# A change to a kernel

A Trainium2 kernel in raw Bass. Each change is traced through the code before it is run; then its result is given, and at the end why.

## The inputs

From the reference program:

~~~python
D_MODEL = 1024
BATCH = 1
SEQ = 1024
DEPTH = 1
CHUNK = 64
D_MIX = D_MODEL
D_A = D_MIX // 2
H_A = 4
C_A = D_A // H_A
MIX_BLOCK = 128
D_B = D_MIX - D_A
HEAD_DIM = 64
H_B = D_B // HEAD_DIM
KV_B = 2
GQA = H_B // KV_B
WINDOW = 128
WIN_CHUNKS = WINDOW // CHUNK
N_BUCKETS = 32
MAX_DISTANCE = 128
IN_WIDTH = 2 * D_A + D_B + 2 * KV_B * HEAD_DIM
D_FF = -(-8 * D_MODEL // (3 * 256)) * 256
EPS = 1e-6
NEG = -1e30
kernel_name = "hybrid_sgu_swa_sink_t5_trunk"
_drawn_inputs = setup_inputs
def setup_inputs(seed: int = 0) -> dict:
    key = jax.random.key(seed)
    ks = jax.random.split(key, 18)
    f32 = jnp.float32
    nrm = lambda k, shape, s: jax.random.normal(k, shape, f32) * s
    return {
        "x": nrm(ks[0], (BATCH, SEQ, D_MODEL), 1.0),
        "mix_norm_g": 1.0 + nrm(ks[1], (DEPTH, D_MODEL), 0.05),
        "w_in": nrm(ks[2], (DEPTH, D_MODEL, IN_WIDTH), D_MODEL ** -0.5),
        "sgu_ln_g": 1.0 + nrm(ks[3], (DEPTH, D_A), 0.05),
        "sgu_ln_b": nrm(ks[4], (DEPTH, D_A), 0.02),
        "sgu_w": nrm(ks[5], (DEPTH, H_A, MIX_BLOCK, MIX_BLOCK), MIX_BLOCK ** -0.5),
        "sgu_b": 1.0 + nrm(ks[6], (DEPTH, H_A, MIX_BLOCK), 0.1),
        "sinks": nrm(ks[7], (DEPTH, H_B), 0.5),
        "rel_bias": nrm(ks[8], (N_BUCKETS, H_B), 0.5),
        "group_norm_g": 1.0 + nrm(ks[9], (DEPTH, D_MIX), 0.05),
        "w_out": nrm(ks[10], (DEPTH, D_MIX, D_MODEL), D_MIX ** -0.5),
        "ffn_norm_g": 1.0 + nrm(ks[11], (DEPTH, D_MODEL), 0.05),
        "w_gate": nrm(ks[12], (DEPTH, D_MODEL, D_FF), D_MODEL ** -0.5),
        "w_up": nrm(ks[13], (DEPTH, D_MODEL, D_FF), D_MODEL ** -0.5),
        "w_down": nrm(ks[14], (DEPTH, D_FF, D_MODEL), D_FF ** -0.5),
        "final_norm_g": 1.0 + nrm(ks[15], (D_MODEL,), 0.05),
    }
def setup_inputs(seed=0):
    import zlib
    import numpy as np
    out = dict(_drawn_inputs(seed))
    spreads = {}
    factors = {'sgu_ln_g': 11.454, 'sgu_ln_b': 27.865, 'sinks': 46.696, 'sgu_b': 3.105}
    for name, (base, spread) in spreads.items():
        noise = np.random.default_rng([zlib.crc32(name.encode()), seed]).standard_normal(out[name].shape)
        drawn = base * np.exp(spread * noise) if base else spread * noise
        out[name] = __import__('jax').numpy.asarray(drawn.astype(out[name].dtype))
    for name, factor in factors.items():
        out[name] = (out[name] * factor).astype(out[name].dtype)
    return out
~~~

## The kernel

This version passes the check below. Parts that the changes do not touch are left out, as marked.

~~~python
import concourse.bass as bass
from concourse import mybir
from contextlib import ExitStack
def bucket_runs(chunk, window, n_buckets, max_distance):
    nb = n_buckets // 2
    exact = nb // 2
    assert max_distance == exact * 2 ** ((nb - exact) // 2)
    def bucket(rel):
        n = abs(rel)
        far = n if n < exact else min(exact + (n * n // (exact * exact)).bit_length() - 1, nb - 1)
        return (nb if rel > 0 else 0) + far
    runs = []
    for at, rel in enumerate(range(1 - window, chunk)):
        if runs and runs[-1][0] == bucket(rel):
            runs[-1][2] = at + 1
# ... lines 16 to 22 stand in the diff
    P = 128
    ROWS, D = x.shape
    T = ROWS // P
    K = D // P
    DA = sgu_ln_g.shape[0]
    HA = sgu_w.shape[0]
    NBUCK, HB = rel_bias.shape
    DH = (D - DA) // HB
    KV = 2
    G = HB // KV
    CH = 64
    NCH = ROWS // CH
    WIN = 2 * CH
    KW = CH + P
# ... lines 37 to 40 left out
    SCALE = DH ** -0.5
    C = 512
    HT = T // 2
    assert T == 8 and K == 8 and HA == 4 and G == 4 and D == 2 * C and DA == C
    BASE = -(-(nc.sbuf_usable_end - nc.sbuf_bytes_remaining) // 64) * 64
    def at(name, kb, shape, dtype=F32):
        n = 4
        for s in shape[1:]:
            n *= s
        offset = BASE + int(kb * 1024)
        assert offset + n <= nc.sbuf_usable_end, name
# ... lines 52 to 61 stand in the diff
    w_lo = [at(f"w_lo{s}", 132 + 8 * s, [P, K, P], F32R) for s in range(4)]
# ... lines 63 to 74 stand in the diff
    sgu_wT, Bc = at("sgu_wT", 202, [P, HA, P]), at("Bc", 204, [P, HA, P])
    NV = K + 2 * HA
    vecs, ones = at("vecs", 206, [NV, P]), at("ones", 206.5, [P, P])
    qT = [at("qT0", 168, [P, NCH // 2, G, CH]), at("qT1", 0, [P, NCH // 2, G, CH])]
    V2 = at("V2", 176, [P, NCH, KV, DH])
# ... lines 80 to 87 left out
    woB_raw = [at(f"woB_raw{j}", 144 + 4 * j, [P, D]) for j in range(4)]
# ... lines 89 to 101 left out
    COMBO_HI.update(B11=B11[:, :, 0], B21=B21[:, :, 0])
    COMBO_LO.update(B11=B11[:, :, 1], B21=B21[:, :, 1])
# ... lines 104 to 115 left out
    WQ = C // 2
# ... lines 117 to 133 left out
    gains = cols(NV)
    grp_g, ln_g, ln_b = gains[:, 0:K], gains[:, K:K + HA], gains[:, K + HA:NV]
    ssq_x, ms_x, rstd_x = cols(T), cols(T), cols(T)
    st_v, mv_v, ms_v, rstd_v = cols(6), cols(2 * T), cols(T), cols(T)
    ssq_ya, ssqA, msA, rA = cols(HA * T), cols(T), cols(T), cols(T)
    ssqB, msB, rB = cols(T), cols(T), cols(T)
    sinks_rep, neg_sink = cols(HB), cols(HB)
    smax, neg_m, sink_d, den, sink_e, den_all, rden = (cols(HB) for _ in range(7))
    minus_half, mix_g = cols(T), cols(K)
# ... lines 143 to 146 left out
    bias_dram = nc.dram_tensor("bias_by_offset", [CH, HB, KW], F32, kind="Internal")
    x2_dram = nc.dram_tensor("x2_rows", [T, P, D], F32, kind="Internal")
# ... lines 149 to 154 stand in the diff
    w_up_k = w_up.rearrange("(k p) n -> p k n", p=P)
# ... lines 156 to 158 left out
    ITEMS = ["k", "v", "u0", "u1", "u2", "u3", "A0", "A1", "A2", "q0", "A3", "q1", "q2", "q3"]
    SLOT = {"k": 0, "v": 1, "u0": 2, "u1": 3, "u2": 0, "u3": 1, "q0": 2, "q1": 3, "q2": 0, "q3": 1}
    UNITS = [(c, h) for c in ("k", "v", "u0", "u1", "u2", "u3") for h in range(2)]
    UNITS += [(f"q{t}", h) for h in range(2) for t in range(G)]
    FREE = {"u2": 2, "u3": 4, "q0": 6, "q1": 8, "q2": 10, "q3": 12}
    NI, NU0, NQ0, NQ1 = len(ITEMS), 4, 12, 16
# ... lines 165 to 167 left out
    ROWS_OF = {"P1": "B11", "P2": "B21", "P3": "B22", "P4": "T4", "P5": "T1", "P6": "T2", "P7": "T3"}
# ... lines 169 to 183 left out
    DOWN_BANK.update(P6=DOWN_BANK["P1"], P7=DOWN_BANK["P1"], P4=DOWN_BANK["P1"], P5=DOWN_BANK["P2"], P3=DOWN_BANK["P2"])
    DOWN_A = {"P1": "A11", "P2": "A12", "P3": "S4", "P4": "A22", "P5": "S1", "P6": "S2", "P7": "S3"}
    DOWN_T = {"P5": 1, "P6": 3, "P7": 0, "P4": 2}
# ... lines 187 to 195 left out
    def split_at(i, p, m):
# ... lines 197 to 226 stand in the diff
            sem(n) for n in ("logits_done", "s_added", "s_max", "negm_ready", "sinkd_ready", "p_ready", "sinke_ready",
                             "den_ready", "rden_ready", "pn_ready"))
# ... lines 229 to 235 stand in the diff
        out_done, out_added, x2_sq, ms2_ready, rstd2_ready, x2n_ready, h2_T, h2_ready = (
            sem(n) for n in ("out_done", "out_added", "x2_sq", "ms2_ready", "rstd2_ready", "x2n_ready", "h2_T",
# ... lines 238 to 250 left out
        x2n_half = sem("x2n_half")
        ssq_ready, fin_mse, fin_rstd, fin_ready, stored = (sem(n) for n in ("ssq_ready", "fin_mse", "fin_rstd", "fin_ready", "stored"))
        block = ctx.enter_context(nc.Block())
# ... lines 254 to 262 stand in the diff
                    sp.wait_ge(item_split, n - 1)
                if c[0] == "A":
                    m = int(c[1])
                    sp.dma_start(raw[n % 2][:], w_out[m * P:(m + 1) * P, :]).then_inc(raw_in[n % 2], 16)
                else:
                    col = COL[c] if c in COL else (0 if c[0] == "u" else 2 * DA) + int(c[1]) * P
                    if c[0] == "q":
                        src = [w_in_k[:, :, 2 * DA + g * G * DH + int(c[1]) * DH:2 * DA + g * G * DH + (int(c[1]) + 1) * DH] for g in range(KV)]
                        dst = raw[n % 2][:].rearrange("p (k g d) -> p k g d", k=K, g=KV)
                        for g in range(KV):
# ... lines 273 to 288 stand in the diff
            sp.dma_start(vecs[K:K + HA, :], sgu_ln_g.rearrange("(k p) -> k p", p=P)).then_inc(setup_in, 16)
            sp.dma_start(vecs[K + HA:NV, :], sgu_ln_b.rearrange("(k p) -> k p", p=P)).then_inc(setup_in, 16)
# ... lines 291 to 304 stand in the diff
            sp.wait_ge(ya_ready, 2 * HA)
            sp.wait_ge(bias_out, 16)
            for t2 in range(2):
# ... lines 308 to 313 left out
            sp.wait_ge(unit_done, NQ1)
            sp.dma_start(xr[2][:], xt[2]).then_inc(xr_in[2], 16)
            sp.wait_ge(unit_done, NQ1 + 2)
# ... lines 317 to 323 stand in the diff
                if extra:
                    sp.dma_start(A11x[m][:], src).then_inc(A12_in[m], 16)
                elif block == "A11":
# ... lines 327 to 479 left out
        def _(pool):
# ... lines 481 to 483 left out
            nc.gpsimd.affine_select(out=ident[:], in_=ident[:], compare_op=ALU.not_equal, fill=1.0, base=0,
                                    pattern=[[-1, P]], channel_multiplier=1).then_inc(ident_ready, 1)
            def root(src, ms, dst, n, mse, done, value):
# ... lines 487 to 520 stand in the diff
                sub = nc.gpsimd.tensor_tensor
# ... lines 522 to 605 left out
        def _(pe):
            mm = nc.tensor.matmul
            def split_mm(dst, lhs, rhs, start, stop, onto=False):
# ... lines 609 to 668 stand in the diff
                    last = split_mm(ps[:, j % 2, :], (w_hi[s][:, k], w_lo[s][:, k]), (hT_hi[half][:, k], hT_lo[half][:, k]), k == 0, k == K - 1)
                last.then_inc(unit_done, 1)
            def spatial(m):
                h, half = m // 2, m % 2
                pe.wait_ge(vn_ready, T)
                if m >= 2:
                    pe.wait_ge(ya_mixed, m - 1)
# ... lines 676 to 682 stand in the diff
                if m >= 2:
                    pe.wait_ge(ya_squared, m - 1)
                for t in range(HT):
# ... lines 686 to 701 stand in the diff
                if m:
                    ya_rows(m - 1)
            unit(NQ0)
# ... lines 705 to 902 left out
        @block.scalar
# ... lines 904 to 930 stand in the diff
                ARRIVED[n % 2] += 32 if c[0] == "q" else 16
                act_e.wait_ge(raw_in[n % 2], ARRIVED[n % 2])
                if c[0] == "A":
                    m = int(c[1])
                    if m == 0:
                        act_e.wait_ge(va_done, T)
                        act_e.wait_ge(gains_ready, 1)
                    actv(woA_hi[:, m, :], raw[n % 2][:], ACT.Copy, scale=grp_g[:, m:m + 1]).then_inc(item_hi, 1)
                else:
                    if c in FREE:
                        act_e.wait_ge(unit_done, FREE[c])
                    if c in ("u0", "u1"):
                        act_e.wait_ge(wv_split, K)
# ... lines 944 to 992 stand in the diff
                if m == 0:
# ... lines 994 to 1022 stand in the diff
                    for ci in range(2):
# ... lines 1024 to 1037 left out
            def yb_to_sbuf(r):
# ... lines 1039 to 1047 left out
                actv(yb[r % 2][:, 0], yb_raw[:], ACT.Copy).then_inc(yb_hi_ready, 1)
            def yb_square(r):
# ... lines 1050 to 1056 stand in the diff
            def x2_square(r):
# ... lines 1058 to 1061 left out
            def h2_split(r, kh):
                flat = "p k n -> p (k n)"
                act_e.wait_ge(h2_T, 2 * r + kh + 1)
                src = ps[:, H2_BANK[r, kh], :]
# ... lines 1066 to 1081 left out
            def weight_hi(i, p, m):
# ... lines 1083 to 1092 left out
                else:
                    act_e.wait_ge(w_summed, summed_at(i, {"P5": "S1", "P6": "S2", "P7": "S3", "P3": "S4"}[p], m))
                    if i == 0 and p == "P3":
# ... lines 1096 to 1108 stand in the diff
                pass
# ... lines 1110 to 1277 left out
        @block.vector
# ... lines 1279 to 1305 stand in the diff
                if c[0] == "A":
                    m = int(c[1])
                    stt(woA_lo[:, m, :], raw[n % 2][:], grp_g[:, m:m + 1], woA_hi[:, m, :].bitcast(F32), ALU.mult, ALU.subtract).then_inc(item_split, 1)
                else:
                    s = SLOT[c]
# ... lines 1311 to 1363 stand in the diff
                if m == 0:
                    dve.wait_ge(Bc_ready, 1)
# ... lines 1366 to 1406 stand in the diff
                    dve.wait_ge(sinks_ready, 1)
# ... lines 1408 to 1498 left out
            def weight_lo(i, p, m):
# ... lines 1500 to 1508 left out
                src = A22s[m] if p == "P4" else w_r[p, m]
# ... lines 1510 to 1516 stand in the diff
            add_out(0, 0)
# ... lines 1518 to 1673 left out
            for n in range(HT):
                add_product(len(PR) - 1, n)
# ... lines 1676 to 1682 stand in the diff
    import concourse.bacc as _bacc
    from concourse import mybir as _mybir
# ... lines 1685 to 1693 stand in the diff
    shape = arrays["in_x"].shape
    out = nc.dram_tensor("out_0", shape, _mybir.dt.float32, kind="ExternalOutput").ap()
# ... lines 1696 to 1698 left out
~~~

## The check

Each version is built for the chip and then run in the instruction-level simulator with its race detector on. The run must end, and the outputs must be finite and agree with the reference within bounds. A version can fail by a data race, a semaphore race, a deadlock, NaN or inf, wrong values, a read of memory that it has not written, or a refusal by the build. The simulator fills memory that was never written with NaN and refuses most reads of bytes that still belong to an earlier tile.

## Change 1, to the kernel above

~~~diff
--- before.py
+++ after.py
@@ -16,7 +16,7 @@
         else:
             runs.append([bucket(rel), at, at + 1])
     return runs
-def hybrid_trunk_layer(nc, x, mix_norm_g, w_in, sgu_ln_g, sgu_ln_b, sgu_w, sgu_b, sinks, rel_bias,
+def hybrid_trunk_layer(nc, x, xT, mix_gT, w_in, sgu_ln_g, sgu_ln_b, sgu_w, sgu_b, sinks, rel_bias,
                        group_norm_g, w_out, ffn_norm_g, w_gate, w_up, w_down, final_norm_g, out):
     F32, F32R = mybir.dt.float32, mybir.dt.float32r
     ALU, ACT, AX = mybir.AluOpType, mybir.ActivationFunctionType, mybir.AxisListType
@@ -52,10 +52,10 @@
         return nc.alloc_sbuf_tensor_at(name, shape, dtype, offset=offset)
     hT_hi = [at(f"hT_hi{h}", 32 * h, [P, K, C], F32R) for h in range(2)]
     hT_lo = [at(f"hT_lo{h}", 32 * h + 16, [P, K, C], F32R) for h in range(2)]
+    hT_raw = [at(f"hT_raw{h}", 32 * h + 16, [P, K, C]) for h in range(2)]
     wv_hi, wv_lo = at("wv_hi", 64, [P, K, C], F32R), at("wv_lo", 80, [P, K, C], F32R)
-    xs = [at(f"xs{s}", 96 + 4 * s, [P, D]) for s in range(3)]
-    xn = [at(f"xn{s}", 108 + 4 * s, [P, D]) for s in range(2)]
-    v_sb = [at(f"v_sb{s}", 116 + 2 * s, [P, DA]) for s in range(2)]
+    xs = [at(f"xs{s}", 96 + 4 * s, [P, D]) for s in range(4)]
+    v_sb = [at(f"v_sb{s}", 112 + 2 * s, [P, DA]) for s in range(4)]
     by_offset = at("by_offset", 120, [CH, HB, KW])
     rel_rep = at("rel_rep", 126, [CH, NBUCK, HB])
     w_hi = [at(f"w_hi{s}", 128 + 8 * s, [P, K, P], F32R) for s in range(4)]
@@ -63,12 +63,10 @@
     wv_raw = [at(f"wv_raw{j}", 144 + 4 * j, [P, 2, C]) for j in range(4)]
     raw = [at(f"raw{s}", 160 + 4 * s, [P, D]) for s in range(2)]
     vn = at("vn", 168, [P, T, DA])
-    g_rows = at("g_rows", 184, [K, P])
     bsB = at("bsB", 188, [P, HA, P])
     sgu_raw = at("sgu_raw", 190, [P, HA, P])
-    u_sb = at("u_sb", 184, [P, C])
     ya_raw = [at(f"ya_raw{s}", 186 + 2 * s, [P, C]) for s in range(2)]
-    ya_sq = at("ya_sq", 190, [P, HT, P])
+    roots = [at("roots0", 184, [P, C]), at("roots1", 190, [P, C])]
     kT, vT = at("kT", 192, [P, CH + ROWS]), at("vT", 196.25, [P, CH + ROWS])
     ident = at("ident", 200.5, [P, P])
     small = at("small", 201, [P, 256])
@@ -149,6 +147,7 @@
     a_dram = {n: nc.dram_tensor(f"act_{n}", [IT, P, C], F32, kind="Internal") for n in ("A11", "A12", "A22", "S1", "S2", "S3", "S4")}
     wT_dram = nc.dram_tensor("w_down_T", [IT, 4, P, C], F32, kind="Internal")
     xt = x.rearrange("(t p) d -> t p d", p=P)
+    assert tuple(xT.shape) == (2, K, P, C) and tuple(mix_gT.shape) == (P, K)
     ot = out.rearrange("(t p) d -> t p d", p=P)
     w_in_k = w_in.rearrange("(k p) n -> p k n", p=P)
     w_gate_k = w_gate.rearrange("(k p) n -> p k n", p=P)
@@ -197,30 +196,30 @@
         return NP * i + PREP[i].index((p, m)) + 1
     def done_at(i, p, m):
         return NP * i + IDX[p, m] + 1
-    WARM, WARM1 = 10, 14
+    WARM = 24
+    ROOT_BANK, MIX_BANK = (2, 7), (3, 6)
     STORES = [[slice(0, D)]] * (T - 1) + [[slice(0, C), slice(C, D)]]
     with ExitStack() as ctx:
         ps = ctx.enter_context(nc.psum_tensor("ps", [P, 8, C], F32))
         def sem(name):
             return ctx.enter_context(nc.semaphore(name))
         ident_set, ident_ready, consts_ready, zero_ready = (sem(n) for n in ("ident_set", "ident_ready", "consts_ready", "zero_ready"))
-        mixg_T, mixg_ready = sem("mixg_T"), sem("mixg_ready")
         mixg_in, rel_in, setup_in, ffng_in, fin_in = (
             sem(n) for n in ("mixg_in", "rel_in", "setup_in", "ffng_in", "fin_in"))
         bias_out, bias_in, rel_built = sem("bias_out"), sem("bias_in"), sem("rel_built")
         setup_T, gains_ready, wT_copied, wT_ready, rowsum_done, Bc_ready, sinks_ready = (
             sem(n) for n in ("setup_T", "gains_ready", "wT_copied", "wT_ready", "rowsum_done", "Bc_ready", "sinks_ready"))
-        x_in = [sem(f"x_in{s}") for s in range(3)]
-        x_sq, x_mse, x_rstd, xn_ready, hT_T, hT_hi_ready, hT_ready = (
-            sem(n) for n in ("x_sq", "x_mse", "x_rstd", "xn_ready", "hT_T", "hT_hi_ready", "hT_ready"))
-        wv_in = [sem(f"wv_in{j}") for j in range(4)]
+        x_in = [sem(f"x_in{s}") for s in range(4)]
+        x_sq, x_mse, x_rstd, rstd_T, roots_ready, hT_hi_ready, hT_ready = (
+            sem(n) for n in ("x_sq", "x_mse", "x_rstd", "rstd_T", "roots_ready", "hT_hi_ready", "hT_ready"))
+        block_in = [sem(f"block_in{k}") for k in range(K)]
         wv_hi_ready, wv_split = sem("wv_hi_ready"), sem("wv_split")
         va_done, v_ready, v_bn, v_stats, v_mse, v_rstd, vn_ready = (
             sem(n) for n in ("va_done", "v_ready", "v_bn", "v_stats", "v_mse", "v_rstd", "vn_ready"))
         raw_in = [sem(f"raw_in{s}") for s in range(2)]
         item_hi, item_split, unit_done, unit_out = (sem(n) for n in ("item_hi", "item_split", "unit_done", "unit_out"))
-        mix_done, ya_mixed, ya_mul, ya_hi_ready, ya_ready, ya_T, ya_squared, ya_summed, ssqA_ready, msA_ready, rA_ready = (
-            sem(n) for n in ("mix_done", "ya_mixed", "ya_mul", "ya_hi_ready", "ya_ready", "ya_T", "ya_squared", "ya_summed",
+        mix_done, ya_mixed, u_ready, ya_mul, ya_hi_ready, ya_ready, ya_T, ya_squared, ssqA_ready, msA_ready, rA_ready = (
+            sem(n) for n in ("mix_done", "ya_mixed", "u_ready", "ya_mul", "ya_hi_ready", "ya_ready", "ya_T", "ya_squared",
                              "ssqA_ready", "msA_ready", "rA_ready"))
         vwin_T, vwin_ready = sem("vwin_T"), sem("vwin_ready")
         logits_done, s_added, s_max, negm_ready, sinkd_ready, p_ready, sinke_ready, den_ready, rden_ready, pn_ready = (
@@ -229,7 +228,6 @@
         p_T, pT_ready, pv_done, ybraw_ready, yb_hi_ready, yb_ready, yb_T, yb_squared, msB_ready, rB_ready = (
             sem(n) for n in ("p_T", "pT_ready", "pv_done", "ybraw_ready", "yb_hi_ready", "yb_ready", "yb_T", "yb_squared",
                              "msB_ready", "rB_ready"))
-        woB_in = [sem(f"woB_in{j}") for j in range(4)]
         woB_hi_ready, woB_split = sem("woB_hi_ready"), sem("woB_split")
         xr_in = [sem(f"xr_in{s}") for s in range(3)]
         x2_stored = [sem(f"x2_stored{s}") for s in range(3)]
@@ -254,9 +252,11 @@
         @block.sync
         def _(sp):
             def x_load(r):
-                if r >= 3:
-                    sp.wait_ge(xn_ready, r - 2)
-                sp.dma_start(xs[r % 3][:], xt[r]).then_inc(x_in[r % 3], 16)
+                if r >= 4:
+                    sp.wait_ge(x_sq, r - 3)
+                sp.dma_start(xs[r % 4][:], xt[r]).then_inc(x_in[r % 4], 16)
+            def xT_load(h, k):
+                sp.dma_start(hT_raw[h][:, k, :], xT[h, k]).then_inc(block_in[k], 16)
             def item_load(n):
                 c = ITEMS[n]
                 if n >= 2:
@@ -273,16 +273,12 @@
                             sp.dma_start(dst[:, :, g, :], src[g]).then_inc(raw_in[n % 2], 16)
                     else:
                         sp.dma_start(raw[n % 2][:].rearrange("p (k n) -> p k n", k=K), w_in_k[:, :, col:col + P]).then_inc(raw_in[n % 2], 16)
-            x_load(0)
-            sp.dma_start(g_rows[:], mix_norm_g.rearrange("(k p) -> k p", p=P)).then_inc(mixg_in, 16)
-            for j in range(4):
-                sp.dma_start(wv_raw[j][:], w_in_k[:, 2 * j:2 * j + 2, DA:2 * DA]).then_inc(wv_in[j], 16)
-                if j == 1:
-                    x_load(1)
+            sp.dma_start(mix_g, mix_gT).then_inc(mixg_in, 16)
+            for k in range(K):
+                xT_load(0, k)
+                sp.dma_start(wv_raw[k // 2][:, k % 2, :], w_in_k[:, k, DA:2 * DA]).then_inc(block_in[k], 16)
             sp.dma_start(rel_rep[:].rearrange("p b h -> p (b h)"),
                          rel_bias.rearrange("b h -> (b h)").partition_broadcast(CH)).then_inc(rel_in, 16)
-            x_load(2)
-            item_load(0)
             sp.dma_start(vecs[0:HA, :], group_norm_g[0:DA].rearrange("(k p) -> k p", p=P)).then_inc(setup_in, 16)
             sp.dma_start(vecs[HA:K, :].rearrange("t (g d) -> t g d", g=KV),
                          group_norm_g[DA:D].rearrange("(g t d) -> t g d", g=KV, t=G)).then_inc(setup_in, 16)
@@ -291,14 +287,18 @@
             sp.dma_start(sgu_raw[:], sgu_w.rearrange("h p q -> p h q")).then_inc(setup_in, 16)
             sp.dma_start(sinks_rep, sinks.partition_broadcast(P)).then_inc(setup_in, 16)
             sp.dma_start(bsB[:].rearrange("p h n -> p (h n)"), sgu_b.rearrange("h n -> (h n)").partition_broadcast(P)).then_inc(setup_in, 16)
-            x_load(3)
-            item_load(1)
+            for r in range(4):
+                xT_load(1, 2 * r)
+                x_load(r)
+                xT_load(1, 2 * r + 1)
+            item_load(0)
             x_load(4)
             x_load(5)
+            item_load(1)
+            x_load(6)
+            x_load(7)
             item_load(2)
-            x_load(6)
             item_load(3)
-            x_load(7)
             for n in range(4, NI):
                 item_load(n)
             sp.wait_ge(ya_T, 2 * HA)
@@ -317,7 +317,7 @@
             for t in range(G):
                 for g in range(KV):
                     row = DA + (g * G + t) * DH
-                    sp.dma_start(woB_raw[t][g * DH:(g + 1) * DH, :], w_out[row:row + DH, :]).then_inc(woB_in[t], 16)
+                    sp.dma_start(woB_raw[t][g * DH:(g + 1) * DH, :], w_out[row:row + DH, :]).then_inc(block_in[t], 16)
             def weights(i, block, m, extra=False):
                 kh, f = {"A11": (0, 0), "A12": (1, 0), "A21": (0, 1), "A22": (1, 1)}[block]
                 src = w_gu[m][:, 4 * kh:4 * kh + 4, (2 * i + f) * P:(2 * i + f + 1) * P]
@@ -487,34 +487,32 @@
                 nc.gpsimd.tensor_scalar(ms, src, 1.0 / n, EPS, ALU.mult, ALU.add).then_inc(mse, 1)
                 pool.wait_ge(mse, value)
                 nc.gpsimd.tensor_tensor(dst, ms, minus_half[:, 0:dst.shape[1]], ALU.pow).then_inc(done, 1)
-            def x_root(r):
-                pool.wait_ge(x_sq, r + 1)
-                root(ssq_x[:, r:r + 1], ms_x[:, r:r + 1], rstd_x[:, r:r + 1], D, x_mse, x_rstd, r + 1)
+            def x_roots(h):
+                cs = slice(HT * h, HT * h + HT)
+                pool.wait_ge(x_sq, HT * h + HT)
+                root(ssq_x[:, cs], ms_x[:, cs], rstd_x[:, cs], D, x_mse, x_rstd, h + 1)
             def v_root(r):
                 pool.wait_ge(v_stats, r + 1)
                 nc.gpsimd.tensor_scalar(ms_v[:, r:r + 1], mv_v[:, 2 * r + 1:2 * r + 2], EPS, None, ALU.add).then_inc(v_mse, 1)
                 pool.wait_ge(v_mse, r + 1)
                 nc.gpsimd.tensor_tensor(rstd_v[:, r:r + 1], ms_v[:, r:r + 1], minus_half[:, 0:1], ALU.pow).then_inc(v_rstd, 1)
             pool.wait_ge(consts_ready, 1)
-            x_root(0)
             nc.gpsimd.memset(ones[:], 1.0).then_inc(zero_ready, 1)
             nc.gpsimd.memset(kT[:, 0:CH], 0.0).then_inc(zero_ready, 1)
             nc.gpsimd.memset(vT[:, 0:CH], 0.0).then_inc(zero_ready, 1)
-            x_root(1)
-            x_root(2)
             pool.wait_ge(rel_in, 16)
             runs = bucket_runs(CH, WIN, NBUCK, 128)
             for n, (b, lo, hi) in enumerate(runs):
                 last = nc.gpsimd.tensor_copy(by_offset[:, :, lo:hi],
                                              rel_rep[:, b, :].unsqueeze(2).to_broadcast([CH, HB, hi - lo]))
-                if n == len(runs) // 2:
-                    v_root(0)
-                    x_root(3)
+                if n == len(runs) // 3:
+                    x_roots(0)
+                    for r in range(HT):
+                        v_root(r)
             last.then_inc(rel_built, 1)
-            for r in range(1, T):
+            x_roots(1)
+            for r in range(HT, T):
                 v_root(r)
-                if r + 3 < T:
-                    x_root(r + 3)
             pool.wait_ge(ssqA_ready, 1)
             root(ssqA, msA, rA, DA, msA_ready, rA_ready, 1)
             def w_sum(i, n, m):
@@ -609,60 +607,49 @@
                 mm(dst, lhs[0], rhs[0], start=start, stop=False, skip_group_check=onto)
                 mm(dst, lhs[0], rhs[1], start=False, stop=False, skip_group_check=onto)
                 return mm(dst, lhs[1], rhs[0], start=False, stop=stop, skip_group_check=onto)
-            def rows_T(r):
-                pe.wait_ge(xn_ready, r + 1)
-                if r >= 1:
-                    pe.wait_ge(hT_ready, 2 * r)
-                for half in range(2):
-                    for k in range(4):
-                        a = (4 * half + k) * P
-                        last = nc.tensor.transpose(ps[:, 6 + half, k * P:(k + 1) * P], xn[r % 2][:, a:a + P], ident[:])
-                    last.then_inc(hT_T, 1)
-            def gate_rows(r, ks):
-                rows = slice((r % HT) * P, (r % HT + 1) * P)
-                for k in ks:
-                    if k == 0:
-                        pe.wait_ge(hT_ready, 2 * r + 1)
-                        if r >= 2:
-                            pe.wait_ge(v_ready, r - 1)
-                    if k == 4:
-                        pe.wait_ge(hT_ready, 2 * r + 2)
-                    if r == 0:
-                        pe.wait_ge(wv_split, k + 1)
-                    last = split_mm(ps[:, r % 2, :], (hT_hi[r // HT][:, k, rows], hT_lo[r // HT][:, k, rows]),
-                                    (wv_hi[:, k], wv_lo[:, k]), k == 0, k == K - 1)
-                return last
+            def gate_block(h, k):
+                pe.wait_ge(hT_ready, K * h + k + 1)
+                if h == 0:
+                    pe.wait_ge(wv_split, k + 1)
+                for t in range(HT):
+                    rows = slice(t * P, (t + 1) * P)
+                    last = split_mm(ps[:, HT * h + t, :], (hT_hi[h][:, k, rows], hT_lo[h][:, k, rows]), (wv_hi[:, k], wv_lo[:, k]), k == 0, k == K - 1)
+                    if k == K - 1:
+                        last.then_inc(va_done, 1)
+            def roots_T(h):
+                pe.wait_ge(x_rstd, h + 1)
+                pe.wait_ge(v_ready, HT * h + 3 + h)
+                for t in range(HT):
+                    r = HT * h + t
+                    last = nc.tensor.transpose(ps[:, ROOT_BANK[h], t * P:(t + 1) * P], rstd_x[:, r:r + 1].to_broadcast([P, P]), ident[:])
+                last.then_inc(rstd_T, 1)
             pe.wait_ge(ident_ready, 1)
             for n in range(WARM):
                 nc.tensor.transpose(ps[:, 0, 0:P], ident[:], ident[:])
-            pe.wait_ge(mixg_in, 16)
-            nc.tensor.transpose(ps[:, 2, 0:K], g_rows[:], ident[0:K, 0:K]).then_inc(mixg_T, 1)
-            for n in range(WARM1):
-                nc.tensor.transpose(ps[:, 0, 0:P], ident[:], ident[:])
-            rows_T(0)
-            for r in range(T):
-                first = 4 if r else 6
-                gate_rows(r, range(first))
-                if r + 1 < T:
-                    rows_T(r + 1)
-                gate_rows(r, range(first, K)).then_inc(va_done, 1)
-                if r == 1:
+            for k in range(K):
+                gate_block(0, k)
+                if k == 5:
                     pe.wait_ge(setup_in, 112)
                     for h in range(HA):
                         last = nc.tensor.transpose(ps[:, 5, h * P:(h + 1) * P], sgu_raw[:, h, :], ident[:])
                     last.then_inc(setup_T, 1)
-                    pe.wait_ge(setup_in, 112)
                     nc.tensor.transpose(ps[:, 4, 0:NV], vecs[:], ident[0:NV, 0:NV]).then_inc(setup_T, 1)
-                if r == 3:
+            pe.wait_ge(gains_ready, 1)
+            pe.wait_ge(wT_copied, 1)
+            for k in range(K):
+                gate_block(1, k)
+                if k == 4:
                     pe.wait_ge(wT_ready, 1)
                     pe.wait_ge(zero_ready, 3)
+                    pe.wait_ge(v_ready, HT)
                     mm(ps[:, 3, :], ones[:], sgu_wT[:].rearrange("q h p -> q (h p)"), start=True, stop=True).then_inc(rowsum_done, 1)
+                    roots_T(0)
             def unit(j):
                 c, half = UNITS[j]
                 pe.wait_ge(item_split, ITEMS.index(c) + 1)
-                if j < 2:
-                    pe.wait_ge(v_ready, T - 1 + j)
-                else:
+                if NU0 + 2 <= j < NQ0 + 2:
+                    pe.wait_ge(ya_mul, j - 1 - NU0)
+                elif j >= 2:
                     pe.wait_ge(unit_out, j - 1)
                 s = SLOT[c]
                 for k in range(K):
@@ -676,7 +663,7 @@
                 else:
                     pe.wait_ge(Bc_ready, 1)
                 for t in range(HT):
-                    last = mm(ps[:, 2 + m % 2, t * P:(t + 1) * P], vn[:, HT * half + t, h * P:(h + 1) * P], sgu_wT[:, h, :], start=True, stop=True)
+                    last = mm(ps[:, MIX_BANK[m % 2], t * P:(t + 1) * P], vn[:, HT * half + t, h * P:(h + 1) * P], sgu_wT[:, h, :], start=True, stop=True)
                 last.then_inc(mix_done, 1)
             def ya_rows(m):
                 pe.wait_ge(ya_mul, m + 1)
@@ -686,16 +673,18 @@
                     last = nc.tensor.transpose(ps[:, 4 + m % 2, t * P:(t + 1) * P], ya_raw[m % 2][:, t * P:(t + 1) * P], ident[:])
                 last.then_inc(ya_T, 1)
             def value_windows(w):
-                if w < 2:
+                if w in (0, 3):
                     pe.wait_ge(ya_mixed, 2 * HA)
                 else:
                     pe.wait_ge(ya_squared, 2 * HA)
                 for c in range(4):
                     a = (4 * w + c) * CH
-                    last = nc.tensor.transpose(ps[:, 2 + w, c * P:(c + 1) * P], vT[:, a:a + WIN], ident[:])
+                    last = nc.tensor.transpose(ps[:, 3 + w, c * P:(c + 1) * P], vT[:, a:a + WIN], ident[:])
                 last.then_inc(vwin_T, 1)
             for j in range(NU0):
                 unit(j)
+                if j == 0:
+                    roots_T(1)
             for m in range(2 * HA):
                 unit(NU0 + m)
                 spatial(m)
@@ -904,27 +893,21 @@
         def _(act_e):
             actv = nc.scalar.activation
             def square(r):
-                act_e.wait_ge(x_in[r % 3], 16 * (r // 3 + 1))
-                if r >= 2:
-                    act_e.wait_ge(hT_T, 2 * r - 2)
-                actv(xn[r % 2][:], xs[r % 3][:], ACT.Square, accum_out=ssq_x[:, r:r + 1]).then_inc(x_sq, 1)
-            def hT_split(r, halves=range(2)):
-                rows = slice((r % HT) * P, (r % HT + 1) * P)
-                for half in halves:
-                    act_e.wait_ge(hT_T, 2 * r + half + 1)
-                    actv(hT_hi[r // HT][:, 4 * half:4 * half + 4, rows], ps[:, 6 + half, :].rearrange("p (k n) -> p k n", k=4),
-                         ACT.Copy).then_inc(hT_hi_ready, 1)
+                act_e.wait_ge(x_in[r % 4], 16 * (r // 4 + 1))
+                actv(xs[r % 4][:], xs[r % 4][:], ACT.Square, accum_out=ssq_x[:, r:r + 1]).then_inc(x_sq, 1)
+            def xT_block(h, k):
+                act_e.wait_ge(block_in[k], 48 if h else 32)
+                actv(hT_hi[h][:, k, :], hT_raw[h][:, k, :], ACT.Copy).then_inc(hT_hi_ready, 1)
             def wv_block(k):
                 if k == 0:
-                    act_e.wait_ge(mixg_ready, 1)
-                if k % 2 == 0:
-                    act_e.wait_ge(wv_in[k // 2], 16)
+                    act_e.wait_ge(mixg_in, 16)
                 actv(wv_hi[:, k, :], wv_raw[k // 2][:, k % 2, :], ACT.Copy, scale=mix_g[:, k:k + 1]).then_inc(wv_hi_ready, 1)
             def gated_rows(r):
                 act_e.wait_ge(va_done, r + 1)
-                if r >= 2:
-                    act_e.wait_ge(vn_ready, r - 1)
-                actv(v_sb[r % 2][:], ps[:, r % 2, :], ACT.Gelu_apprx_tanh).then_inc(v_ready, 1)
+                act_e.wait_ge(x_rstd, r // HT + 1)
+                if r >= 4:
+                    act_e.wait_ge(vn_ready, r - 3)
+                actv(v_sb[r % 4][:], ps[:, r, :], ACT.Gelu_apprx_tanh, scale=rstd_x[:, r:r + 1]).then_inc(v_ready, 1)
             ARRIVED = [0, 0]
             def item(c):
                 n = ITEMS.index(c)
@@ -944,49 +927,38 @@
                     for k in range(K):
                         last = actv(w_hi[SLOT[c]][:, k, :], raw[n % 2][:, k * P:(k + 1) * P], ACT.Copy, scale=mix_g[:, k:k + 1])
                     last.then_inc(item_hi, 1)
-            square(0)
-            wv_block(0)
-            wv_block(1)
-            hT_split(0)
-            wv_block(2)
-            wv_block(3)
-            wv_block(4)
-            square(1)
-            for k in range(5, K):
+            for k in range(K):
+                xT_block(0, k)
                 wv_block(k)
-            square(2)
-            for r in range(T):
-                if r + 1 < T:
-                    hT_split(r + 1)
-                if r + 3 < T:
-                    square(r + 3)
-                if r in (1, 2):
-                    item({1: "k", 2: "v"}[r])
+            for r in range(HT):
+                xT_block(1, 2 * r)
+                square(r)
+                xT_block(1, 2 * r + 1)
+            for r in range(HT):
                 gated_rows(r)
-                if r in (3, 4):
-                    item({3: "u0", 4: "u1"}[r])
-                if r == 4:
-                    act_e.wait_ge(rel_built, 1)
-                    act_e.dma_start(bias_dram.ap()[:, :, 0:CH + WIN - 1], by_offset[:, :, 0:CH + WIN - 1]).then_inc(bias_out, 16)
-            def evict(j):
-                c, half = UNITS[j]
-                act_e.wait_ge(unit_done, j + 1)
-                src = ps[:, j % 2, :]
-                rows = slice(CH + half * C, CH + (half + 1) * C)
-                if c == "k":
-                    if half == 0:
-                        act_e.wait_ge(zero_ready, 3)
-                    last = actv(kT[:, rows], src, ACT.Copy)
-                elif c == "v":
-                    last = actv(vT[:, rows], src, ACT.Copy)
-                elif c[0] == "u":
-                    m = j - NU0
-                    if m:
-                        act_e.wait_ge(ya_mul, m)
-                    last = actv(u_sb[:], src, ACT.Gelu_apprx_tanh)
-                else:
-                    last = actv(qT[half][:, :, int(c[1]), :], src.rearrange("p (c q) -> p c q", q=CH), ACT.Copy, scale=SCALE)
-                last.then_inc(unit_out, 1)
+            item("k")
+            square(4)
+            square(5)
+            item("v")
+            square(6)
+            square(7)
+            act_e.wait_ge(rel_built, 1)
+            act_e.dma_start(bias_dram.ap()[:, :, 0:CH + WIN - 1], by_offset[:, :, 0:CH + WIN - 1]).then_inc(bias_out, 16)
+            item("u0")
+            item("u1")
+            def roots_copy(h):
+                act_e.wait_ge(rstd_T, h + 1)
+                if h:
+                    act_e.wait_ge(setup_T, 1)
+                actv(roots[h][:], ps[:, ROOT_BANK[h], :], ACT.Copy).then_inc(roots_ready, 1)
+            roots_copy(0)
+            for r in range(HT, T):
+                gated_rows(r)
+            roots_copy(1)
+            def u_gelu(m):
+                act_e.wait_ge(unit_out, NU0 + m + 1)
+                u = ps[:, (NU0 + m) % 2, :]
+                actv(u, u, ACT.Gelu_apprx_tanh).then_inc(u_ready, 1)
             def ya_hi_rows(m):
                 h, half = m // 2, m % 2
                 act_e.wait_ge(ya_mul, m + 1)
@@ -994,29 +966,24 @@
                     act_e.wait_ge(bias_out, 16)
                 actv(ya[:, HT * half:HT * half + HT, 0, h, :], ya_raw[m % 2][:].rearrange("p (t n) -> p t n", n=P), ACT.Copy).then_inc(ya_hi_ready, 1)
             def ya_square(m):
+                h, half = m // 2, m % 2
                 act_e.wait_ge(ya_T, m + 1)
-                if m:
-                    act_e.wait_ge(ya_summed, m)
-                actv(ya_sq[:].rearrange("p t n -> p (t n)"), ps[:, 4 + m % 2, :], ACT.Square).then_inc(ya_squared, 1)
-            evict(0)
-            evict(1)
+                for t in range(HT):
+                    part, r = ps[:, 4 + m % 2, t * P:(t + 1) * P], HT * half + t
+                    last = actv(part, part, ACT.Square, accum_out=ssq_ya[:, h * T + r:h * T + r + 1])
+                last.then_inc(ya_squared, 1)
             item("u2")
-            evict(2)
-            evict(3)
             item("u3")
             NEXT = {0: ["A0"], 1: ["A1"], 2: ["A2"], 3: ["q0"], 4: ["A3"], 5: ["q1"], 6: ["q2"]}
             for m in range(2 * HA):
-                evict(NU0 + m)
+                u_gelu(m)
                 ya_hi_rows(m)
                 if m:
                     ya_square(m - 1)
                 for c in NEXT.get(m, []):
                     item(c)
             item("q3")
-            evict(NQ0)
             ya_square(2 * HA - 1)
-            for n in range(1, 4):
-                evict(NQ0 + n)
             def probabilities(r):
                 act_e.wait_ge(negm_ready, r + 1)
                 for g in range(KV):
@@ -1050,7 +1017,7 @@
                 act_e.wait_ge(yb_T, r + 1)
                 actv(ps[:, 6, :], ps[:, 6, :], ACT.Square, accum_out=ssqB[:, r:r + 1]).then_inc(yb_squared, 1)
             def woB_piece(t):
-                act_e.wait_ge(woB_in[t], 32)
+                act_e.wait_ge(block_in[t], 80)
                 if t == 0:
                     act_e.wait_ge(unit_done, NU)
                 actv(woB_hi[:, t, :], woB_raw[t][:], ACT.Copy, scale=grp_g[:, HA + t:HA + t + 1]).then_inc(woB_hi_ready, 1)
@@ -1096,13 +1063,9 @@
                         act_e.wait_ge(x2n_ready, T)
                 src = A22s[m] if p == "P4" else w_r[p, m]
                 actv(w_h[p, m][:], src[:], ACT.Copy).then_inc(w_hi_ready, 1)
-            evict(NQ1)
             for _half in probabilities(0):
                 pass
-            evict(NQ1 + 1)
-            evict(NQ1 + 2)
             probs_to_sbuf(0, 0)
-            evict(NQ1 + 3)
             probs_to_sbuf(0, 1)
             yb_to_sbuf(0)
             for _half in probabilities(1):
@@ -1279,27 +1242,20 @@
         def _(dve):
             tt, ts, stt = nc.vector.tensor_tensor, nc.vector.tensor_scalar, nc.vector.scalar_tensor_tensor
             copy = nc.vector.tensor_copy
-            def norm_rows(r):
-                dve.wait_ge(x_rstd, r + 1)
-                ts(xn[r % 2][:], xs[r % 3][:], rstd_x[:, r:r + 1], None, ALU.mult).then_inc(xn_ready, 1)
-            def rows_lo(r):
-                rows = slice((r % HT) * P, (r % HT + 1) * P)
-                for half in range(2):
-                    ks = slice(4 * half, 4 * half + 4)
-                    dve.wait_ge(hT_hi_ready, 2 * r + half + 1)
-                    tt(hT_lo[r // HT][:, ks, rows], ps[:, 6 + half, :].rearrange("p (k n) -> p k n", k=4),
-                       hT_hi[r // HT][:, ks, rows].bitcast(F32), ALU.subtract).then_inc(hT_ready, 1)
+            def xT_lo(h, k):
+                dve.wait_ge(hT_hi_ready, K * h + k + 1)
+                tt(hT_lo[h][:, k, :], hT_raw[h][:, k, :], hT_hi[h][:, k, :].bitcast(F32), ALU.subtract).then_inc(hT_ready, 1)
             def wv_block(k):
                 dve.wait_ge(wv_hi_ready, k + 1)
                 stt(wv_lo[:, k, :], wv_raw[k // 2][:, k % 2, :], mix_g[:, k:k + 1], wv_hi[:, k, :].bitcast(F32), ALU.mult, ALU.subtract).then_inc(wv_split, 1)
             def v_normal(r):
                 dve.wait_ge(v_ready, r + 1)
-                nc.vector.bn_stats(st_v, v_sb[r % 2][:]).then_inc(v_bn, 1)
+                nc.vector.bn_stats(st_v, v_sb[r % 4][:]).then_inc(v_bn, 1)
                 dve.wait_ge(v_bn, r + 1)
                 nc.vector.bn_aggr(mv_v[:, 2 * r:2 * r + 2], st_v).then_inc(v_stats, 1)
             def v_centre(r):
                 dve.wait_ge(v_rstd, r + 1)
-                ts(vn[:, r, :], v_sb[r % 2][:], mv_v[:, 2 * r:2 * r + 1], rstd_v[:, r:r + 1], ALU.subtract, ALU.mult).then_inc(vn_ready, 1)
+                ts(vn[:, r, :], v_sb[r % 4][:], mv_v[:, 2 * r:2 * r + 1], rstd_v[:, r:r + 1], ALU.subtract, ALU.mult).then_inc(vn_ready, 1)
             def item(c):
                 n = ITEMS.index(c)
                 dve.wait_ge(item_hi, n + 1)
@@ -1311,53 +1267,65 @@
                     for k in range(K):
                         last = stt(w_lo[s][:, k, :], raw[n % 2][:, k * P:(k + 1) * P], mix_g[:, k:k + 1], w_hi[s][:, k, :].bitcast(F32), ALU.mult, ALU.subtract)
                     last.then_inc(item_split, 1)
-            dve.wait_ge(mixg_T, 1)
-            copy(mix_g, ps[:, 2, 0:K]).then_inc(mixg_ready, 1)
-            norm_rows(0)
-            dve.wait_ge(mixg_ready, 1)
-            wv_block(0)
-            wv_block(1)
-            rows_lo(0)
-            wv_block(2)
-            wv_block(3)
-            wv_block(4)
-            wv_block(5)
-            norm_rows(1)
-            wv_block(6)
-            wv_block(7)
-            for r in range(T):
-                if r + 1 < T:
-                    rows_lo(r + 1)
-                if r + 2 < T:
-                    norm_rows(r + 2)
-                if r in (1, 2, 5):
-                    item({1: "k", 2: "v", 5: "u1"}[r])
-                if r >= 1:
+            def setup_copies():
+                dve.wait_ge(setup_T, 2)
+                copy(gains, ps[:, 4, 0:NV]).then_inc(gains_ready, 1)
+                copy(sgu_wT[:].rearrange("p h n -> p (h n)"), ps[:, 5, :]).then_inc(wT_copied, 1)
+                dve.wait_ge(wT_copied, 1)
+                nc.vector.memset(sgu_wT[CH:P, :, 0:CH], 0.0).then_inc(wT_ready, 1)
+            def offsets():
+                dve.wait_ge(rowsum_done, 1)
+                dve.wait_ge(gains_ready, 1)
+                dve.wait_ge(setup_in, 112)
+                for h in range(HA):
+                    last = stt(Bc[:, h, :], ps[:, 3, h * P:(h + 1) * P], ln_b[:, h:h + 1], bsB[:, h, :], ALU.mult, ALU.add)
+                last.then_inc(Bc_ready, 1)
+                for ci in range(2):
+                    for t2 in range(2):
+                        rows = slice(t2 * CH, (t2 + 1) * CH)
+                        last = ts(neg_sink[rows].rearrange("p (g c a) -> p g c a", g=KV, c=2)[:, :, ci, :],
+                                  sinks_rep[rows].rearrange("p (g a b) -> p g a b", g=KV, a=2)[:, :, :, t2], -1.0, None, ALU.mult)
+                last.then_inc(sinks_ready, 1)
+            for k in range(K):
+                xT_lo(0, k)
+                wv_block(k)
+            xT_lo(1, 0)
+            setup_copies()
+            for k in range(1, K):
+                xT_lo(1, k)
+            for r in range(HT):
+                v_normal(r)
+                if r:
                     v_centre(r - 1)
+            v_centre(HT - 1)
+            item("k")
+            item("v")
+            offsets()
+            item("u0")
+            item("u1")
+            for r in range(HT, T):
                 v_normal(r)
-                if r == 3:
-                    item("u0")
-                if r == 2:
-                    dve.wait_ge(setup_T, 2)
-                    copy(gains, ps[:, 4, 0:NV]).then_inc(gains_ready, 1)
-                    copy(sgu_wT[:].rearrange("p h n -> p (h n)"), ps[:, 5, :]).then_inc(wT_copied, 1)
-                    dve.wait_ge(wT_copied, 1)
-                    nc.vector.memset(sgu_wT[CH:P, :, 0:CH], 0.0).then_inc(wT_ready, 1)
-                if r == 4:
-                    dve.wait_ge(rowsum_done, 1)
-                    dve.wait_ge(gains_ready, 1)
-                    dve.wait_ge(setup_in, 112)
-                    for h in range(HA):
-                        last = stt(Bc[:, h, :], ps[:, 3, h * P:(h + 1) * P], ln_b[:, h:h + 1], bsB[:, h, :], ALU.mult, ALU.add)
-                    last.then_inc(Bc_ready, 1)
-                    dve.wait_ge(setup_in, 112)
-                    for ci in range(2):
-                        for t2 in range(2):
-                            rows = slice(t2 * CH, (t2 + 1) * CH)
-                            last = ts(neg_sink[rows].rearrange("p (g c a) -> p g c a", g=KV, c=2)[:, :, ci, :],
-                                      sinks_rep[rows].rearrange("p (g a b) -> p g a b", g=KV, a=2)[:, :, :, t2], -1.0, None, ALU.mult)
-                    last.then_inc(sinks_ready, 1)
+                if r > HT:
+                    v_centre(r - 1)
             v_centre(T - 1)
+            def evict(j):
+                c, half = UNITS[j]
+                dve.wait_ge(unit_done, j + 1)
+                dve.wait_ge(roots_ready, half + 1)
+                src, root = ps[:, j % 2, :], roots[half][:]
+                rows = slice(CH + half * C, CH + (half + 1) * C)
+                if c == "k":
+                    if half == 0:
+                        dve.wait_ge(zero_ready, 3)
+                    last = tt(kT[:, rows], src, root, ALU.mult)
+                elif c == "v":
+                    last = tt(vT[:, rows], src, root, ALU.mult)
+                elif c[0] == "u":
+                    last = tt(src, src, root, ALU.mult)
+                else:
+                    chunks = "p (c q) -> p c q"
+                    last = stt(qT[half][:, :, int(c[1]), :], src.rearrange(chunks, q=CH), SCALE, root.rearrange(chunks, q=CH), ALU.mult, ALU.mult)
+                last.then_inc(unit_out, 1)
             def ya_mix(m):
                 h = m // 2
                 dve.wait_ge(mix_done, m + 1)
@@ -1366,41 +1334,46 @@
                 if m >= 2:
                     dve.wait_ge(ya_T, m - 1)
                     dve.wait_ge(ya_ready, m - 1)
-                stt(ya_raw[m % 2][:].rearrange("p (t n) -> p t n", n=P), ps[:, 2 + m % 2, :].rearrange("p (t n) -> p t n", n=P), ln_g[:, h:h + 1],
+                stt(ya_raw[m % 2][:].rearrange("p (t n) -> p t n", n=P), ps[:, MIX_BANK[m % 2], :].rearrange("p (t n) -> p t n", n=P), ln_g[:, h:h + 1],
                     Bc[:, h, :].unsqueeze(1).to_broadcast([P, HT, P]), ALU.mult, ALU.add).then_inc(ya_mixed, 1)
             def ya_gate(m):
                 dve.wait_ge(ya_mixed, m + 1)
-                dve.wait_ge(unit_out, NU0 + m + 1)
-                tt(ya_raw[m % 2][:], ya_raw[m % 2][:], u_sb[:], ALU.mult).then_inc(ya_mul, 1)
+                dve.wait_ge(u_ready, m + 1)
+                tt(ya_raw[m % 2][:], ya_raw[m % 2][:], ps[:, (NU0 + m) % 2, :], ALU.mult).then_inc(ya_mul, 1)
             def ya_lo_rows(m):
                 h, half = m // 2, m % 2
                 rows = slice(HT * half, HT * half + HT)
                 dve.wait_ge(ya_hi_ready, m + 1)
                 tt(ya[:, rows, 1, h, :], ya_raw[m % 2][:].rearrange("p (t n) -> p t n", n=P), ya[:, rows, 0, h, :].bitcast(F32), ALU.subtract).then_inc(ya_ready, 1)
-            def ya_sum(m):
-                h, half = m // 2, m % 2
-                dve.wait_ge(ya_squared, m + 1)
-                nc.vector.tensor_reduce(ssq_ya[:, h * T + HT * half:h * T + HT * half + HT], ya_sq[:], AX.X, ALU.add).then_inc(ya_summed, 1)
+            def value_copy(w):
+                dve.wait_ge(vwin_T, w + 1)
+                copy(V2[:, 4 * w:4 * w + 4].rearrange("p c a d -> p (c a d)"), ps[:, 3 + w, :]).then_inc(vwin_ready, 1)
             NEXT = {0: ["A0"], 1: ["A1"], 2: ["A2"], 3: ["q0"], 4: ["A3"], 5: ["q1"], 6: ["q2"]}
+            evict(0)
+            evict(1)
             item("u2")
-            ya_mix(0)
+            evict(2)
+            evict(3)
             item("u3")
             for m in range(2 * HA):
+                evict(NU0 + m)
+                ya_mix(m)
                 ya_gate(m)
-                if m + 1 < 2 * HA:
-                    ya_mix(m + 1)
                 ya_lo_rows(m)
-                if m:
-                    ya_sum(m - 1)
                 for c in NEXT.get(m, []):
                     item(c)
+            evict(NQ0)
             item("q3")
-            ya_sum(2 * HA - 1)
-            dve.wait_ge(ya_summed, 2 * HA)
+            evict(NQ0 + 1)
+            value_copy(0)
+            dve.wait_ge(ya_squared, 2 * HA)
             nc.vector.tensor_reduce(ssqA, ssq_ya.rearrange("p (h t) -> p t h", h=HA), AX.X, ALU.add).then_inc(ssqA_ready, 1)
-            for w in range(4):
-                dve.wait_ge(vwin_T, w + 1)
-                copy(V2[:, 4 * w:4 * w + 4].rearrange("p c a d -> p (c a d)"), ps[:, 2 + w, :]).then_inc(vwin_ready, 1)
+            value_copy(1)
+            evict(NQ0 + 2)
+            value_copy(2)
+            value_copy(3)
+            evict(NQ0 + 3)
+            evict(NQ1)
             def add_bias(r):
                 if r == 0:
                     dve.wait_ge(bias_in, 32)
@@ -1510,7 +1483,10 @@
                 tt(w_l[p, m][:], src[:], w_h[p, m][:].bitcast(F32), ALU.subtract).then_inc(w_split, 1)
             add_bias(0)
             maxima(0)
+            evict(NQ1 + 1)
             normal_probs(0)
+            evict(NQ1 + 2)
+            evict(NQ1 + 3)
             add_bias(1)
             maxima(1)
             yb_lo(0)
@@ -1676,7 +1652,7 @@
                 if n:
                     final(HT + n - 1)
             final(T - 1)
-_INS = ["x", "mix_norm_g", "w_in", "sgu_ln_g", "sgu_ln_b", "sgu_w", "sgu_b", "sinks", "rel_bias",
+_INS = ["x", "xT", "mix_gT", "w_in", "sgu_ln_g", "sgu_ln_b", "sgu_w", "sgu_b", "sinks", "rel_bias",
         "group_norm_g", "w_out", "ffn_norm_g", "w_gate", "w_up", "w_down", "final_norm_g"]
 def kernel(**inputs):
     import numpy as _np
@@ -1685,9 +1661,11 @@
     from concourse.bass_utils import run_bass_kernel_spmd as _run
     nc = _bacc.Bacc("TRN2", target_bir_lowering=False, num_devices=1)
     arrays, args = {}, []
+    x, g = _np.asarray(inputs["x"]), _np.asarray(inputs["mix_norm_g"])
+    laid = {"xT": x.reshape(2, x.shape[1] // 2, -1, 128).transpose(0, 2, 3, 1), "mix_gT": g.reshape(-1, 128).T}
     for name in _INS:
-        a = _np.ascontiguousarray(inputs[name])
-        if name not in ("rel_bias", "final_norm_g"):
+        a = _np.ascontiguousarray(laid[name] if name in laid else inputs[name])
+        if name not in laid and name not in ("rel_bias", "final_norm_g"):
             a = a.reshape(a.shape[1:])
         arrays[f"in_{name}"] = a
         args.append(nc.dram_tensor(f"in_{name}", a.shape, _mybir.dt.from_np(a.dtype), kind="ExternalInput").ap())
~~~

### Trace

1. Hunks in order.
- Signature: `xT`, `mix_gT` replace `mix_norm_g`.
- SBUF: `hT_raw` on `hT_lo` bytes; `xs` 4 slots, `v_sb` 4 slots at 112; `roots` at 184 and 190; `g_rows`, `xn`, `u_sb`, `ya_sq` go.
- `WARM` 24; `ROOT_BANK` (2,7); `MIX_BANK` (3,6).
- Semaphores: `block_in[0..7]` replaces `wv_in` and `woB_in`; `rstd_T`, `roots_ready`, `u_ready` added; `mixg_T`, `mixg_ready`, `xn_ready`, `hT_T`, `ya_summed` removed.
- Sync: new load order, `xT_load`, `x_load` modulo 4; woB pieces increment `block_in[t]`.
- Pool: `x_roots(h)` over four columns, reordered `v_root`.
- PE: `gate_block`, `roots_T`, new waits in `unit`, mix banks, value windows in banks 3..6.
- ACT: `xT_block`, scaled Gelu, `roots_copy`, `u_gelu`, squares in place; evictions leave.
- DVE: `xT_lo`, `setup_copies`, `offsets`, `evict`, `value_copy`, new order.
- Host: `xT`, `mix_gT` laid out.

2. Host layout. x is (1,1024,1024); the reshape gives (2,512,8,128), the transpose (2,8,128,512), matching `(2, K, P, C)`. `mix_gT` is (128,8) and lands in `mix_g`, K columns. Element [p,k] is g[128k+p], as the old transpose gave. Shapes agree.

3. SBUF overlaps. `v_sb` takes 112 to 120 KiB, below `by_offset`. `roots1`, 190 to 192, lies on `sgu_raw`. Can it be overwritten before `sgu_raw` is transposed? `roots_copy(1)` has `act_e.wait_ge(setup_T, 1)`, whose first increment follows the four `sgu_raw` transposes. `ya_raw[1]` at 188 lies on `bsB`; `ya_mix` waits `Bc_ready`, which follows its reads. `qT0` on `vn` is written at unit 12, issued on PE after every `spatial`; matmuls complete in program order, as the Trainium skill's TensorE page states. All ordered.

4. `hT_raw` to `hT_lo`. ACT reads raw block k into `hT_hi` and increments `hT_hi_ready`; DVE waits `K*h+k+1` and subtracts in place at equal addresses. An fp32 `tensor_tensor` has only 1x, so the exact-overlap write follows its own read. No fault there.

5. `block_in`, by hand for k=0. Sync issues, with no wait among them:
- `xT_load(0, 0)`: +16 on `block_in[0]`;
- `wv_raw[0][:, 0, :]`: +16 on `block_in[0]`;
- the other seven pairs, `rel_rep`, the setup loads;
- `xT_load(1, 0)`: +16 on `block_in[0]`.

Then ACT does `act_e.wait_ge(block_in[k], 32 if h else ...)`; precisely, `48 if h else 32`, so 32 for h=0. Does anything hold back the third DMA until that wait is met? In `for r in range(4)`, `xT_load(1, 2 * r)` has no wait, and `x_load(r)` waits only under `if r >= 4`. The first sync wait is `x_load(4)`'s `x_sq` 1, after all eight second-half loads. So three DMAs can be in flight on one semaphore.

6. What the count can mean. The Trainium skill's DMA page says a DMA posts its 16 as separate engine completions, completion is not FIFO for one issuing engine, and when two in-flight DMAs share a semaphore a lower threshold can pass before the earlier one has landed. Value 32 can therefore consist of 16 from `xT(0,0)`, some from `wv` and some from `xT(1,0)`. For k=4 and k=7 the same holds; `xT_load(1, 7)` is merely later on the queue. The data behind it are `hT_raw[0][:, k]` and `wv_raw`, read by `xT_block(0,k)` and `wv_block(k)` on that wait alone.

Does a later line make 32 exact? The h=1 wait of 48 counts all three, so it is sound, but comes after the h=0 reads. By contrast `setup_in` is always waited at 112, its full seven DMAs. The suspicion stands: different increments can meet the wait of 32.

7. `block_in[t]` for woB: the wait is 80 = 48+32. Those loads follow `sp.wait_ge(unit_done, NQ1)` and more, after the 48 was consumed; both halves are counted. This one is exact.

8. `x_in[r % 4]`: loads 4..7 wait `x_sq` r-3, after the square of the slot. Waits are 16 then 32, one DMA in flight each. Exact.

9. PSUM. Gate h=0 fills banks 0..3; `setup_T` transposes use 4 and 5 at k=5; h=1 into 4..7 first waits `gains_ready` and `wT_copied`. Rowsum into bank 3 waits `v_ready` 4, and `roots_T(0)` into bank 2 waits 3. `roots_T(1)` into bank 7 waits 4+3+1 = 8. `spatial(0)` in bank 3 waits `Bc_ready`; `spatial(1)` in bank 6 waits `vn_ready` 8. Units: j=2 waits `unit_out` 1; j=6 waits `ya_mul` 1, the last reader of unit 4's bank 0; j=13 waits `ya_mul` 8; j=14 waits `unit_out` 13. Banks are handed over in order.

10. Deadlock in the prologue. PE h=0 k=5 needs `setup_in` 112, which sync issues freely. ACT `gated_rows(0)` needs `x_rstd` 1; Pool needs `x_sq` 4, issued before it on ACT. PE h=1 k=4 needs `v_ready` 4 and `wT_ready`; DVE gives the latter before `v_normal`. `gated_rows(4)` needs `x_rstd` 2, hence `x_sq` 8, whose squares precede it, and `vn_ready` 1. `roots_copy(1)` needs `v_ready` 8 through PE, issued earlier on ACT. `item("u2")` needs `unit_done` 2; unit 1 has no eviction wait. No cycle in the printed part. The PE order after `unit(NQ0)` is left out, so the tail against `value_copy` and the last evictions cannot be settled.

11. Legality and values. `evict` and `ya_gate` have one PSUM tensor input each, the other in SBUF. ACT writes fp32 in PSUM. `roots_T` transposes a broadcast column, giving rstd along the free dimension; multiplying units by it replaces the earlier row scaling. `mix_g` is read by ACT after `mixg_in` 16 and by DVE after `wv_hi_ready`. These hold.

12. Weighing. The one fault found is structural and early: the 32-wait on `block_in[k]` while a third, unordered DMA increments the same semaphore. It would be met before any later phase, and the stale read it allows has the same cause. Remaining doubt lies in whether the detector credits same-queue DMA order, which the DMA page denies. The forecast is a semaphore race.

Verdict before the run: it fails with a semaphore race (chance of passing: 30 in 100).

### Result

The version failed with a semaphore race.

~~~text
SemaphoreRace: SP (I-297) increments semaphore 130:block_in0 from 32 to 48 and is not ordered after Activation (I-6737)'s wait for it >= 32, which can be met by SP (I-273) (incremented it to 16), SP (I-274) (incremented it to 32) and also by SP (I-274) (incremented it to 32) and this update: on hardware the wait may pass after either.
~~~

## Trying a fix

Steps 5 and 6 found this fault: semaphore 130 is `block_in[0]`, SP I-273 and I-274 bring it to 32, and I-297 is `xT_load(1, 0)`, raising it to 48 without order after Activation's wait I-6737. Each `k` needs that order, which `hT_hi_ready` can supply.

~~~diff
--- before.py
+++ after.py
@@ -257,4 +257,6 @@
                 sp.dma_start(xs[r % 4][:], xt[r]).then_inc(x_in[r % 4], 16)
             def xT_load(h, k):
+                if h:
+                    sp.wait_ge(hT_hi_ready, k + 1)
                 sp.dma_start(hT_raw[h][:, k, :], xT[h, k]).then_inc(block_in[k], 16)
             def item_load(n):
~~~

The count `k + 1` on `hT_hi_ready` proves that `xT_block(0, k)` passed its wait of 32, so the third increment follows that wait for all eight blocks. No semaphore is added. The new waits close no cycle: the first-half loads are issued earlier, and those activations need only them and `mixg_in`. The first fault may have hidden another, most likely in left-out tail code or in the back-to-back use of `st_v`. Chance of passing: 77 in 100.

The patched version failed with a data race.

~~~text
RaceCondition: Single-core race (core 0)
WRITE(small_91) without proper synchronization with prior op READ(small_91) which is DVE instruction #29, but this WRITE is only synchronized with DVE instructions through #28.
Prior Instruction I-8285 : DVE BNStatsAggregate wait:S[v_bn]>=1 out=[dt.float32@small_91_set+46:[[256, 128], [1, 2]]] in=[dt.float32@small_91_set+40:[[256, 128], [1, 6]]]  update:S[v_stats]++1
Current Instruction I-8287 : DVE BNStats wait:S[v_ready]>=2 out=[dt.float32@small_91_set+40:[[256, 128], [1, 6]]] in=[dt.float32@v_sb1_62_set:[[512, 128], [1, 512]]]  update:S[v_bn]++1
  Fil
~~~

### A second try, on top of the first

The first fault is gone, and another that it hid now shows. The message is cut after its two instructions. I-8285 is `bn_aggr` for `r` 0: it reads `st_v` at `small` column 40 and increments `v_stats`. I-8287 is `bn_stats` for `r` 1: it writes the same six columns after waiting only for `v_ready` 2. Before the change `v_centre(0)` preceded `v_normal(1)`, and its `v_rstd` wait implied `v_stats` 1. The new loops call `v_normal(r)` before `v_centre(r - 1)`, so that wait comes too late, from rows 0 to 1, 1 to 2 and onward in both halves. A repair must order each overwrite after the preceding read. Waiting for `v_stats` `r` inside `v_normal` covers both loops and keeps their new order; a second statistics buffer would need more columns.

~~~diff
--- before.py
+++ after.py
@@ -1253,4 +1253,6 @@
             def v_normal(r):
                 dve.wait_ge(v_ready, r + 1)
+                if r:
+                    dve.wait_ge(v_stats, r)
                 nc.vector.bn_stats(st_v, v_sb[r % 4][:]).then_inc(v_bn, 1)
                 dve.wait_ge(v_bn, r + 1)
~~~

Before `bn_stats` of row `r`, exactly `r` aggregations have been issued on the Vector engine, so the wait is reachable and proves that the last one finished reading `st_v`. It needs no other engine and adds no cycle. The other printed reuses, `v_sb`, `ya_raw`, `roots` and the PSUM banks, have ordering chains. What remains is a later race likely to rest on left-out lines, such as the tail's banks or reused bytes. Chance of passing: 77 in 100.

The patched version passed the check.

The run confirms that both waits together pass the check; the patched version was not run on a chip. The patch cures both faults. It gives up some overlap: each second-half load, and every sync load queued behind it, now waits for a first-half conversion. The `st_v` wait is redundant at `r` 4, where `v_centre(3)` already supplies that order. That wait was not run without the first.

## Why change 1 failed

The first message gives the deciding rule: an increment that a wait does not count must be ordered after that wait or after the increments that it counts. I-297 was ordered after neither. The Trainium skill's DMA page supports it, so a chip is exposed too: ACT could split `hT_raw[0]` or `wv_raw` bytes not yet landed. Before the change each `wv_in[j]` counted one load.

The second message's rule is that issue order on the Vector engine does not license overwriting bytes which an earlier instruction reads; the write needs a wait or an explicit drain that covers that reader.

The trace in hindsight. Steps 5 and 6 decided the first result, which settles step 12's doubt: issue on one queue does not order these increments. The trace omits `st_v`: the new order of `v_normal` and `v_centre` leaves its reuse unordered for every `r` from 1 except 4. The second run showed that this alone still fails the check once the load race is gone. Step 10 left the tail open because it rests on left-out lines; the patched version passed with that tail unchanged.

To carry over. When loads are merged onto one semaphore, check for each wait below the total that every increment it does not count is ordered after the wait, or after the increments that it counts. When calls on one engine are reordered, check which reuse of a buffer the old order's waits had covered.
